# A change to a kernel

A Trainium2 kernel in raw Bass. Each change is traced through the code before it is run; then its result is given, and at the end why.

## The inputs

From the reference program:

~~~python
D_MODEL = 2048
BATCH = 1
SEQ = 256
DEPTH = 2
CHUNK = 64
N_META = 16
ROPE_THETA = 500000.0
NORM_EPS = 1e-5
N_A_LAYERS = DEPTH // 2
N_B_LAYERS = DEPTH - N_A_LAYERS
A_HEADS = 8
A_HEAD_DIM = D_MODEL // (2 * A_HEADS)
A_ROT = A_HEAD_DIM // 4
A_QBLOCK = 128
B_HEAD_DIM = 64
B_Q_HEADS = D_MODEL // B_HEAD_DIM
B_KV_HEADS = 4
B_GROUP = B_Q_HEADS // B_KV_HEADS
B_ROT = B_HEAD_DIM // 4
WINDOW = 128
WINDOW_CHUNKS = WINDOW // CHUNK
DEPTH_2 = 1
Q_BLOCK = 128
SB_HEAD_DIM = 128
SB_WIDTH = D_MODEL // 4
SB_HEADS = SB_WIDTH // SB_HEAD_DIM
FOX_HEAD_DIM = 128
FOX_WIDTH = D_MODEL // 4
FOX_HEADS = FOX_WIDTH // FOX_HEAD_DIM
RWKV_HEAD_DIM = 64
RWKV_WIDTH = D_MODEL // 2
RWKV_HEADS = RWKV_WIDTH // RWKV_HEAD_DIM
DECAY_LORA = 64
AAA_LORA = 64
GATE_LORA = 160
RWKV_IN = 3 * RWKV_WIDTH + DECAY_LORA + AAA_LORA + GATE_LORA
N_BRANCHES = 3
N_IN = 3 * SB_WIDTH + 3 * FOX_WIDTH + FOX_HEADS + RWKV_IN + N_BRANCHES * D_MODEL
D_FF = 4 * D_MODEL
RMS_EPS = 1e-6
def setup_inputs(seed=0):
    out = dict(first_inputs(seed))
    for name, value in second_inputs(seed + 1).items():
        if name != "x":
            out[name + "_2"] = value
    return out
def setup_inputs(seed=0):
    import zlib
    import numpy as np
    out = dict(_drawn_inputs(seed))
    spreads = {}
    factors = {'a_lambda_k2': 3.162,
     'a_subln': 4.431,
     'kv_norm': 8.0,
     'b_norm': 8.0,
     'b_sinks': 8.0,
     'rwkv_k_k_2': 51.884,
     'rwkv_ln_w_2': 2.737,
     'rwkv_ln_b_2': 25.241}
    for name, (base, spread) in spreads.items():
        noise = np.random.default_rng([zlib.crc32(name.encode()), seed]).standard_normal(out[name].shape)
        drawn = base * np.exp(spread * noise) if base else spread * noise
        out[name] = jnp.asarray(drawn.astype(out[name].dtype))
    for name, factor in factors.items():
        out[name] = (out[name] * factor).astype(out[name].dtype)
    return out
~~~

## The kernel

This version passes the check below. Parts that the changes do not touch are left out, as marked.

~~~python
from contextlib import ExitStack
import concourse.bass as bass
import numpy as np
from concourse import mybir
ALU = mybir.AluOpType
ACT = mybir.ActivationFunctionType
F32 = mybir.dt.float32
F32R = mybir.dt.float32r
AX = mybir.AxisListType
D = 2048
SEQ = 256
META = 16
NT = SEQ + META
KT = D // 128
# ... lines 15 to 36 left out
    at, n = {}, 0
    for name, size in sizes:
        at[name] = (n, n + size)
# ... lines 40 to 46 left out
C_AT, C_N = columns([("ident", 128), ("ones", 128), ("hones", 128), ("tri", 128), ("after", 128),
                     ("not_after", 128), ("future", 128), ("id64", 64), ("cent", 64), ("strict", 64), ("incl", 64), ("lev1t", 64)]
                    + [(f"lev{b}", 64) for b in LEVELS]
                    + [("reset", 512), ("cos_a", META + NT), ("sin_a", META + NT), ("cos_b", NT), ("sin_b", NT),
                       ("low", 128), ("high", 128), ("neg", 64), ("sel", 4 * 128)])
class Steps:
    def __init__(self, sem, names):
        self.sem, self.per = sem, len(names)
        self.at_ = {n: k + 1 for k, n in enumerate(names)}
        assert len(self.at_) == self.per
        self.now = 0
    def step(self, name):
        self.now += 1
        if self.at_[name] != self.now:
            raise ValueError(f"step {name} out of order, at {self.now}")
        self.now %= self.per
        return 1
    def at(self, name, i=0):
        return self.at_[name] + self.per * i
# ... lines 66 to 77 left out
def build(nc, w, x, params, consts, lora, rows, out, spill):
    with ExitStack() as ctx:
        def sb(name, shape, dtype=F32):
            return ctx.enter_context(nc.sbuf_tensor(name, shape, dtype))
        def sem(name):
            return ctx.enter_context(nc.semaphore(name))
        raw = sb("raw", [128, 4, 8, 128])
        wh, wl = sb("wh", [128, 2, 16, 128], F32R), sb("wl", [128, 2, 16, 128], F32R)
        C = sb("C", [128, C_N])
        P = sb("P", [128, P_N])
        xT = sb("xT", [128, KT, NT])
        hh, hl = sb("hh", [128, KT, NT], F32R), sb("hl", [128, KT, NT], F32R)
        og = sb("og", [128, KT, NT])
# ... lines 91 to 103 left out
        ps = ctx.enter_context(nc.psum_tensor("ps", [128, 8, 512], F32))
# ... lines 105 to 119 left out
                raise ValueError(f"arena: {at} of {ARENA}")
            return got
        raw_in = [sem(f"raw_in{s}") for s in range(2)]
        hi_done, lo_done, tile_done = sem("hi_done"), sem("lo_done"), sem("tile_done")
        lora_in = sem("lora_in")
# ... lines 125 to 139 stand in the diff
                                 raw[:, 2 * (m % 2):2 * (m % 2) + 2, :, :].rearrange("p a b c -> p (a b c)"),
                                 ACT.Copy)\
                .then_inc(hi_done, 1)
        def tile(pe, phase_name, t, i, per, parts, n, m=128, ready=None, late=()):
            q = FIRST[phase_name] + t
            slot = q % 2
            pe.wait_ge(hi_done, q + 1 + per * i)
            for acc, rh, rl, kts in parts:
                for kt in kts:
# ... lines 149 to 153 left out
                    nc.tensor.matmul(acc[0:m, 0:n], wh[:, slot, kt, 0:m], rh[:, kt, 0:n],
                                     start=(kt == kts[0]), stop=False)
                    nc.tensor.matmul(acc[0:m, 0:n], wh[:, slot, kt, 0:m], rl[:, kt, 0:n],
                                     start=False, stop=False)
            for acc, rh, rl, kts in parts:
                for kt in kts:
                    if kt % 8 == 0:
                        pe.wait_ge(lo_done, 2 * q + kt // 8 + 1 + 2 * per * i)
                    ins = nc.tensor.matmul(acc[0:m, 0:n], wl[:, slot, kt, 0:m], rh[:, kt, 0:n],
                                           start=False, stop=(kt == kts[-1]))
            return ins
        def token_tile(pe, q, ahead, k, accs, rh, rl, late=(), between=None):
            slot = q % 2
            high, low = (x[:, slot, :, :].rearrange("p (k c) n -> p k (c n)", k=4) for x in (wh, wl))
            for steps, count in late:
                pe.wait_ge(steps.sem, count)
            pe.wait_ge(hi_done, q + 1 + ahead)
            for j in range(4):
                for b, acc in enumerate(accs):
                    tokens = slice(128 * b, 128 * b + 128)
                    nc.tensor.matmul(acc, rh[:, 4 * k + j, tokens], high[:, j, :], start=(k == 0 and j == 0),
                                     stop=False)
                    nc.tensor.matmul(acc, rl[:, 4 * k + j, tokens], high[:, j, :], start=False, stop=False)
                if between is not None:
                    between(j)
            for j in range(4):
                if j % 2 == 0:
                    pe.wait_ge(lo_done, 2 * q + j // 2 + 1 + 2 * ahead)
                for b, acc in enumerate(accs):
                    tokens = slice(128 * b, 128 * b + 128)
                    ins = nc.tensor.matmul(acc, rh[:, 4 * k + j, tokens], low[:, j, :], start=False,
# ... lines 185 to 187 left out
        def opening(pe, phase_name, acc, rh, rl, n, split, t=0):
            q = FIRST[phase_name] + t
            pe.wait_ge(hi_done, q + 1)
            for kts in (range(12), range(12, KT)):
                for kt in kts:
                    if kt % split.size == 0:
                        pe.wait_ge(split.V.sem, split.V.at(f"l{kt // split.size}"))
                    nc.tensor.matmul(acc[:, 0:n], wh[:, q % 2, kt, :], rh[:, kt, 0:n], start=(kt == 0), stop=False)
                    nc.tensor.matmul(acc[:, 0:n], wh[:, q % 2, kt, :], rl[:, kt, 0:n], start=False, stop=False)
                for kt in kts:
                    if kt % 8 == 0:
                        pe.wait_ge(lo_done, 2 * q + kt // 8 + 1)
                    ins = nc.tensor.matmul(acc[:, 0:n], wl[:, q % 2, kt, :], rh[:, kt, 0:n], start=False,
                                           stop=(kt == 15))
            return ins
        def opening_two(pe, phase_name, accs, rh, rl, n, split):
            for kts in (range(12), range(12, KT)):
                for t, acc in enumerate(accs):
                    q = FIRST[phase_name] + t
                    pe.wait_ge(hi_done, q + 1)
                    for kt in kts:
                        if t == 0 and kt % split.size == 0:
                            pe.wait_ge(split.V.sem, split.V.at(f"l{kt // split.size}"))
                        nc.tensor.matmul(acc[:, 0:n], wh[:, q % 2, kt, :], rh[:, kt, 0:n], start=(kt == 0), stop=False)
                        nc.tensor.matmul(acc[:, 0:n], wh[:, q % 2, kt, :], rl[:, kt, 0:n], start=False, stop=False)
                    for kt in kts:
                        if kt % 8 == 0:
                            pe.wait_ge(lo_done, 2 * q + kt // 8 + 1)
                        ins = nc.tensor.matmul(acc[:, 0:n], wl[:, q % 2, kt, :], rh[:, kt, 0:n], start=False,
# ... lines 217 to 219 left out
        def opening_by_quarter(pe, phase_name, accs, rh, rl, n, split):
            first_ = FIRST[phase_name]
            def high(t, kts):
                for kt in kts:
                    nc.tensor.matmul(accs[t][:, 0:n], wh[:, (first_ + t) % 2, kt, :], rh[:, kt, 0:n], start=(kt == 0),
                                     stop=False)
                    nc.tensor.matmul(accs[t][:, 0:n], wh[:, (first_ + t) % 2, kt, :], rl[:, kt, 0:n], start=False,
                                     stop=False)
            def low(t, kts):
                q = first_ + t
                for kt in kts:
                    if kt % 8 == 0:
                        pe.wait_ge(lo_done, 2 * q + kt // 8 + 1)
# ... lines 233 to 235 left out
            pe.wait_ge(hi_done, first_ + 1)
# ... lines 237 to 240 left out
            pe.wait_ge(hi_done, first_ + 2)
            high(1, range(8))
            pe.wait_ge(split.V.sem, split.V.at("l2"))
# ... lines 244 to 247 left out
            pe.wait_ge(split.V.sem, split.V.at("l3"))
# ... lines 249 to 252 left out
        def part(pe, phase_name, t, k, acc, rh, rl, n):
            q = FIRST[phase_name] + t
            slot = q % 2
            if k == 0:
                pe.wait_ge(hi_done, q + 1)
            if k < 4:
                for kt in range(4 * k, 4 * k + 4):
                    nc.tensor.matmul(acc[:, 0:n], wh[:, slot, kt, :], rh[:, kt, 0:n], start=(kt == 0), stop=False)
                    ins = nc.tensor.matmul(acc[:, 0:n], wh[:, slot, kt, :], rl[:, kt, 0:n], start=False, stop=False)
            else:
                pe.wait_ge(lo_done, 2 * q + k - 3)
                for kt in range(8 * (k - 4), 8 * (k - 4) + 8):
                    ins = nc.tensor.matmul(acc[:, 0:n], wl[:, slot, kt, :], rh[:, kt, 0:n], start=False,
                                           stop=(kt == 15))
            return ins
# ... lines 268 to 271 left out
        def spin(bank, src, n):
            for _ in range(n):
                nc.tensor.matmul(ps[:, bank, 0:128], src, src, start=True, stop=True)
# ... lines 275 to 492 left out
        class Product:
            def __init__(self, name, units, rhs, n, dst, add, split, after=None):
                self.split, self.after = split, after
                self.units, self.rhs, self.n, self.dst, self.add = units, rhs, n, dst, add
                self.V = phase(name, v=" ".join(f"t{t}" for t in range(8)))["v"]
            def high(self, eng, t, quarters):
                q = FIRST[self.units] + t
                if quarters[0] == 0:
                    eng.wait_ge(hi_done, q + 1)
                for k in quarters:
                    eng.wait_ge(self.split.V.sem, self.split.V.at(f"l{k}"))
                    for kt in range(4 * k, 4 * k + 4):
                        for r in self.rhs:
                            nc.tensor.matmul(ps[:, t, 0:self.n], wh[:, q % 2, kt, :], r[:, kt, 0:self.n],
                                             start=(kt == 0 and r is self.rhs[0]), stop=False)
            def low(self, eng, t, quarters):
                q = FIRST[self.units] + t
                for k in quarters:
                    if k % 2 == 0:
                        eng.wait_ge(lo_done, 2 * q + k // 2 + 1)
                    elif k == 3:
                        eng.wait_ge(lo_done, 2 * q + 2)
                    for kt in range(4 * k, 4 * k + 4):
                        ins = nc.tensor.matmul(ps[:, t, 0:self.n], wl[:, q % 2, kt, :], self.rhs[0][:, kt, 0:self.n],
                                               start=False, stop=(kt == KT - 1))
                return ins
            def ends_two(self, eng):
                eng.wait_ge(SB["v"].sem, SB["v"].at("gate", STEPS_B - 1))
                self.low(eng, 0, range(3))
                self.high(eng, 1, range(3))
                self.low(eng, 1, range(3))
                for t in range(2):
                    self.high(eng, t, range(3, 4))
# ... lines 526 to 547 left out
            def act(self, eng, early=None):
                for t in range(2, 16):
                    round_weights(eng, self.units, t)
                    if early is not None:
                        early.act(eng, t - 2)
                if early is not None:
                    round_weights(eng, self.after, 0)
                    early.act(eng, 14)
                    early.act(eng, 15)
                    round_weights(eng, self.after, 1)
# ... lines 558 to 574 left out
            def dve_early(self, eng, early):
                for t in range(16):
                    eng.wait_ge(tile_done, done(self.units, t))
                    o = self.dst[:, t, 0:self.n]
                    nc.vector.tensor_tensor(o, ps[:, t % 4, 0:self.n], o, ALU.add)\
                        .then_inc(self.V.sem, self.V.step(f"t{t % 8}"))
# ... lines 581 to 587 stand in the diff
            V, sum, n = SI["v"], squares_a[:, 0, 0, :], NT
        factor_a = Factor("factor_a", Tokens, 0, 30)
        SA = phase("attn_a",
                   a="k0 k1 q0 q1 v0 v1 vh0 vh1 vh2 e0 e1 e2 e3 e4 e5 g0 wT g1 sqo root",
                   t="scores vt wt pv osum",
                   v="kshuf ksin kcos kadd qcos qshuf qsin qadd mx0 mx1 mxm nb v0 v vm rr rl n0 w0 n1 w1 nm wm gm0 wTm wTml wTl gm1 sqs "
                     "var rstd o0 o1 og0 og1")
        SN = phase("never", v="zero0 weights0 values0 zero1 weights1 values1 low high")["v"]
# ... lines 596 to 606 left out
        lam_steps = phase("lam", v="prod1 prod2 diff neg", t="sum", a="exp")
# ... lines 608 to 621 left out
        def lam_dve(dve):
            V = lam_steps["v"]
            dve.wait_ge(lam_steps["a"].sem, lam_steps["a"].at("exp"))
            nc.vector.tensor_tensor(st[:, LAM:LAM + 1], st[:, LAM + 4:LAM + 5], st[:, LAM + 3:LAM + 4],
                                           ALU.subtract)\
                .then_inc(V.sem, V.step("diff"))
            dve.wait_ge(V.sem, V.at("diff"))
            nc.vector.tensor_scalar(st[:, LAM:LAM + 1], st[:, LAM:LAM + 1], -LAMBDA_INIT, None, ALU.add)\
# ... lines 630 to 635 stand in the diff
            for n, k in enumerate((0, 2, 3)):
                act.wait_ge(x_in[k], 16)
                for kt in range(4 * k, 4 * k + 4):
                    ins = nc.scalar.activation(hh[:, kt, :], xT[:, kt, :], ACT.Copy, scale=p("a", kt))
# ... lines 640 to 646 stand in the diff
                nc.scalar.activation(squares_a[:, k], xT[:, 4 * k:4 * k + 4, :], ACT.Square)\
                    .then_inc(A.sem, A.step(f"q{k}"))
        def start_dve(dve):
            A, V = SI["a"], SI["v"]
            set_once()
            dve.wait_ge(p_in, 16)
            lam_products(dve)
            def rest(k):
                for kt in range(4 * k, 4 * k + 4):
                    if k == 1 and kt == 4:
                        dve.wait_ge(V.sem, V.at("hi"))
                    elif k != 1 and kt % 2 == 0:
                        dve.wait_ge(A.sem, A.at(f"h{2 * max(k - 1, 0) + kt % 4 // 2}"))
                    ins = nc.vector.scalar_tensor_tensor(out=hl[:, kt, :], in0=xT[:, kt, :], scalar=p("a", kt),
                                                         in1=hh[:, kt, :].bitcast(F32), op0=ALU.mult,
                                                         op1=ALU.subtract)
                ins.then_inc(V.sem, V.step(f"l{k}"))
            rest(0)
            dve.wait_ge(x_in[1], 16)
# ... lines 666 to 680 stand in the diff
                                       ("a2", (V.sem, V.at("a1")), q[:, 0], q[:, 2]),
                                       ("f1", (V.sem, V.at("a2")), q[:, 0, 0:2], q[:, 0, 2:4]),
                                       (f"s{KT - 1}", (V.sem, V.at("f1")), q[:, 0, 0], q[:, 0, 1])):
                dve.wait_ge(*ready)
                nc.vector.tensor_tensor(o, o, i_, ALU.add).then_inc(V.sem, V.step(name))
# ... lines 686 to 695 left out
        def set_once():
            for k, w_ in enumerate(wts):
                nc.vector.tensor_scalar(w_[:, 0:128], og[:, 0, 0:128], 0.0, None, ALU.mult)\
                    .then_inc(SN.sem, SN.step(f"zero{k}"))
                nc.vector.tensor_scalar(wms[k], og[:, 0, 0:NT], 0.0, None, ALU.mult)\
                    .then_inc(SN.sem, SN.step(f"weights{k}"))
                nc.vector.tensor_scalar(vs[k][:, 2, :], og[:, 0, 0:256], 0.0, None, ALU.mult)\
                    .then_inc(SN.sem, SN.step(f"values{k}"))
# ... lines 704 to 719 stand in the diff
            mm(ps[:, 2, 0:NT], c("ones"), fa["sqo"][:, 0, :])\
                .then_inc(T.sem, T.step("osum"))
        def attn_a_pe(pe):
            A, T, V = SA["a"], SA["t"], SA["v"]
            p0, p1, pm = fa["p0"], fa["p1"], fa["pm"]
            freed = ("g0", "g1", "k0", "k1", "q0", "q1", "v0", "v1")
            lower, upper = slice(0, 64), slice(64, 128)
            start_pe(pe)
            for i in range(HEADS_A):
                for t in range(0 if i else 2, 7):
                    acc = ps[:, t % 2, :]
                    pe.wait_ge(A.sem, A.at(freed[t], i if t >= 2 else i - 1))
                    if i == 0 and t < 4:
                        for piece in range(6):
# ... lines 734 to 739 left out
                            ins = part(pe, "a", t, piece, acc, hh, hl, NT)
                        ins.then_inc(tile_done, 1)
                    elif t:
                        if t == 6:
                            attn_a_scores(pe, i, lower, upper)
                        tile(pe, "a", 8 * i + t, 0, 0, [(acc, hh, hl, ALL)], NT).then_inc(tile_done, 1)
                    else:
                        for piece in range(6):
                            if piece == 5:
                                attn_a_sum(pe, i - 1)
                            ins = part(pe, "a", 8 * i, piece, acc, hh, hl, NT)
                        ins.then_inc(tile_done, 1)
                pe.wait_ge(A.sem, A.at("v1", i))
                for piece in range(4):
                    part(pe, "a", 8 * i + 7, piece, ps[:, 1, :], hh, hl, NT)
# ... lines 755 to 762 left out
                for piece in (4, 5):
                    ins = part(pe, "a", 8 * i + 7, piece, ps[:, 1, :], hh, hl, NT)
# ... lines 765 to 777 left out
            spin(4, c("ident"), 4)
            attn_a_sum(pe, HEADS_A - 1)
            spin(4, c("ident"), 4)
# ... lines 781 to 807 left out
        def attn_a_act(act):
            A, T, V = SA["a"], SA["t"], SA["v"]
            for i in range(HEADS_A):
                ends = i == HEADS_A - 1
                for t in range(2):
# ... lines 813 to 821 left out
                    if i == 0 and t:
                        act.wait_ge(factor_a.V.sem, factor_a.V.at("col"))
                        nc.scalar.activation(st[:, A_QS:A_QS + 3], st[:, A_COL:A_COL + 3], ACT.Copy, scale=SCALE_A)\
                            .then_inc(SI["a"].sem, SI["a"].step("qs"))
                        for k in range(2):
                            nc.scalar.activation(st[:, A_NS + k:A_NS + k + 5:2], st[:, A_COL:A_COL + 3], ACT.Copy,
                                                 scale=-SCALE_A)\
                                .then_inc(SI["a"].sem, SI["a"].step(f"ns{k}"))
# ... lines 830 to 888 left out
        def attn_a_dve(dve):
# ... lines 890 to 905 left out
            def turn_q(i):
# ... lines 907 to 909 left out
                dve.wait_ge(A.sem, A.at("q1", i))
# ... lines 911 to 924 left out
            for i in range(HEADS_A):
# ... lines 926 to 931 left out
                dve.wait_ge(SN.sem, SN.at("high"))
# ... lines 933 to 939 left out
                dve.wait_ge(SI["a"].sem, SI["a"].at("ns1"))
# ... lines 941 to 1001 left out
                for d in range(2):
                    dve.wait_ge(V.sem, V.at(f"o{d}", i))
                    nc.vector.scalar_tensor_tensor(
                        out=og[:, 2 * i + d, :], in0=fa["o"][:, d, :], scalar=1.0 - LAMBDA_INIT,
                        in1=fa["ga"][:, d, :], op0=ALU.mult, op1=ALU.mult)\
                        .then_inc(V.sem, V.step(f"og{d}"))
# ... lines 1008 to 1122 left out
        def attn_b_pe(pe):
# ... lines 1124 to 1129 left out
            tile(pe, "b", 0, 0, 0, [(ps[:, 0, :], hh, hl, ALL)], SEQ, ready=split_b).then_inc(tile_done, 1)
            turn_kv(pe)
            pe.wait_ge(SK["a"].sem, SK["a"].at("m11"))
            for s in range(STEPS_B):
# ... lines 1134 to 1147 left out
                if not ends:
                    pe.wait_ge(SQ["a"].sem, SQ["a"].at("q", s))
                    tile(pe, "b", 1 + 2 * s, 0, 0, [(ps[:, 0, :], hh, hl, ALL)], SEQ).then_inc(tile_done, 1)
# ... lines 1151 to 1337 left out
        def zz_pe(pe):
# ... lines 1339 to 1348 left out
            def dense(ts):
                for t in ts:
# ... lines 1351 to 1362 left out
                    if t == 3:
                        opening(pe, "zz", acc, hh, hl, SEQ, Quarters(two.V, "l_"), t).then_inc(tile_done, 1)
# ... lines 1365 to 1374 left out
                    else:
                        tile(pe, "zz", t, 0, 0, [(acc, hh, hl, ALL)], SEQ, m=SMALL.get(t, 128)).then_inc(tile_done, 1)
# ... lines 1377 to 1435 left out
        def zz_act(act):
# ... lines 1437 to 1470 left out
            act.dma_start(spill, xT[:, :, 0:SEQ]).then_inc(x_spilled, 16)
# ... lines 1472 to 1544 left out
        def zz_dve(dve):
# ... lines 1546 to 1624 left out
            def landed(t):
                p_, q = (t - 27) // 3, (t - 27) % 3
                o = tmp["rkv"[q]][:, p_, 1:256]
                dve.wait_ge(SZ.sem, SZ.at(f"z{t}"))
                nc.vector.scalar_tensor_tensor(out=o, in0=ps[:, 6 + t % 2, 0:255], scalar=p("rw", 10 * p_ + q), in1=o,
                                               op0=ALU.mult, op1=ALU.add)\
                    .then_inc(SLZ.sem, SLZ.step(f"l{t - 27}"))
# ... lines 1632 to 1688 left out
        def fill(pe, i, parts):
            for part in parts:
# ... lines 1691 to 1693 left out
                if k == 0:
                    pe.wait_ge(hi_done, q + 1)
                    freed(pe, i, t)
                if t in (4, 15):
# ... lines 1698 to 1710 left out
                    else:
                        pe.wait_ge(lo_done, 2 * q + ob + 1)
# ... lines 1713 to 1726 left out
                else:
                    pe.wait_ge(lo_done, 2 * q + k - 3)
# ... lines 1729 to 1933 left out
        def rwkv_act(act):
# ... lines 1935 to 2023 left out
            nc.scalar.activation(yh[:, 0:6, :], og[:, 8:14, 0:256], ACT.Copy)\
                .then_inc(SY["a"].sem, SY["a"].step("h0"))
            act.wait_ge(V.sem, V.at("gy", ROUNDS - 1))
            nc.scalar.activation(yh[:, 6:8, :], og[:, 14:16, 0:256], ACT.Copy)\
                .then_inc(SY["a"].sem, SY["a"].step("h1"))
        def rwkv_dve(dve):
# ... lines 2030 to 2222 left out
            dve.wait_ge(SY["a"].sem, SY["a"].at("h0"))
            nc.vector.tensor_tensor(yl[:, 0:6, :], og[:, 8:14, 0:256], yh[:, 0:6, :].bitcast(F32), ALU.subtract)\
                .then_inc(SY["v"].sem, SY["v"].step("l0"))
            dve.wait_ge(SY["a"].sem, SY["a"].at("h1"))
            nc.vector.tensor_tensor(yl[:, 6:8, :], og[:, 14:16, 0:256], yh[:, 6:8, :].bitcast(F32), ALU.subtract)\
                .then_inc(SY["v"].sem, SY["v"].step("l1"))
# ... lines 2229 to 2238 left out
        def bc_pe(pe):
            for t in range(10):
# ... lines 2241 to 2244 left out
                tile(pe, "gates", t, 0, 0, [(ps[:, 6 + t % 2, :], hh, hl, ALL)], SEQ).then_inc(tile_done, 1)
            for t in range(8):
# ... lines 2247 to 2254 left out
                pe.wait_ge(hi_done, q + 1)
                pe.wait_ge(SY["v"].sem, SY["v"].at("l1"))
# ... lines 2257 to 2262 left out
                for ob in range(2):
                    pe.wait_ge(lo_done, 2 * q + ob + 1)
# ... lines 2265 to 2268 left out
        def bc_act(act):
# ... lines 2270 to 2283 left out
            act.dma_start(xT[:, :, 0:SEQ], spill).then_inc(x_back, 16)
# ... lines 2285 to 2346 left out
        def mix_pe(pe):
            A, T, V = SX["a"], SX["t"], SX["v"]
            opening_two(pe, "mix_out", (ps[:, 0, :], ps[:, 1, :]), hh, hl, SEQ, split_m)
            for t in range(2, KT):
                if t >= 4:
                    pe.wait_ge(V.sem, V.at(f"g{t - 4}"))
                tile(pe, "mix_out", t, 0, 0, [(ps[:, t % 4, :], hh, hl, ALL)], SEQ).then_inc(tile_done, 1)
            pe.wait_ge(V.sem, V.at(f"s{KT - 1}"))
            spin(5, c("ident"), 3)
            column_sums(pe, fx["sum"], T)
            spin(5, c("ident"), 3)
            pe.wait_ge(V.sem, V.at("col"))
            spread_column(pe, fx["col"], T)
            spin(1, c("ident"), 8)
        def mlp_opening(pe):
            A, V = SX["a"], SX["v"]
            first_ = FIRST["mlp"]
            def high(k):
                pe.wait_ge(A.sem, A.at(f"n{k}"))
                for t in range(2):
                    q = first_ + t
                    pe.wait_ge(hi_done, q + 1)
                    for kt in PIECES[k][0]:
                        nc.tensor.matmul(ps[:, t, 0:SEQ], wh[:, q % 2, kt, :], hh[:, kt, 0:SEQ], start=(kt == 0),
                                         stop=False)
                    pe.wait_ge(lo_done, 2 * q + PIECES[k][0][0] // 8 + 1)
                    for kt in PIECES[k][0]:
                        nc.tensor.matmul(ps[:, t, 0:SEQ], wl[:, q % 2, kt, :], hh[:, kt, 0:SEQ], start=False,
                                         stop=False)
            def low(k):
                pe.wait_ge(V.sem, V.at(f"l{k}"))
                for t in range(2):
                    q = first_ + t
                    for kt in PIECES[k][0]:
                        ins = nc.tensor.matmul(ps[:, t, 0:SEQ], wh[:, q % 2, kt, :], hl[:, kt, 0:SEQ], start=False,
# ... lines 2382 to 2384 left out
            def third(k):
                pe.wait_ge(hi_done, first_ + 3)
                for kt in PIECES[k][0]:
                    for r in (hh, hl):
                        nc.tensor.matmul(ps[:, 6, 0:SEQ], third_h[:, kt, :], r[:, kt, 0:SEQ],
                                         start=(kt == 0 and r is hh), stop=False)
            def third_rest(half):
                pe.wait_ge(lo_done, 2 * (first_ + 2) + half + 1)
                for kt in range(8 * half, 8 * half + 8):
                    ins = nc.tensor.matmul(ps[:, 6, 0:SEQ], third_l[:, kt, :], hh[:, kt, 0:SEQ], start=False,
# ... lines 2395 to 2397 left out
            high(0)
            high(1)
            low(0)
            third(0)
            high(2)
            low(1)
            third(1)
            high(3)
            low(2)
            third(2)
            high(4)
# ... lines 2409 to 2415 left out
        def mix_act(act):
            A, T, V = SX["a"], SX["t"], SX["v"]
            for t in range(KT):
                acc = ps[:, t % 4, 0:SEQ]
                act.wait_ge(tile_done, done("mix_out", t))
                if t < KT - 1:
                    round_weights(act, "mix_out", t + 2)
# ... lines 2423 to 2430 left out
                for j in XG_AT.get(t, ()):
                    if j == 0:
                        act.wait_ge(x_back, 16)
                    nc.scalar.activation(fx["xg"][:, j, :], xT[:, j, 0:SEQ], ACT.Copy, scale=p("mlp_pre", j))\
# ... lines 2435 to 2438 left out
            round_weights(act, "mlp", 1)
            for k in range(len(PIECES)):
                f, n, u_ = piece(k)
                act.wait_ge(V.sem, V.at(f"u{k}"))
                nc.scalar.activation(hh[:, f, 0:SEQ], u_, ACT.Copy)\
# ... lines 2444 to 2450 stand in the diff
                                         ACT.Copy)\
                        .then_inc(hi_done, 1)
        def mix_dve(dve):
            A, T, V = SX["a"], SX["t"], SX["v"]
            a, b = (P_AT[g][0] for g in ("mix_post", "mlp_pre"))
            nc.vector.tensor_tensor(fx["both"], P[:, a:a + KT], P[:, b:b + KT], ALU.mult)\
                .then_inc(V.sem, V.step("both"))
            for t in range(KT):
# ... lines 2459 to 2465 left out
                nc.vector.tensor_scalar(og[:, t, 0:SEQ], ps[:, t % 4, 0:SEQ], p("mix_post", t), None, ALU.mult)\
# ... lines 2467 to 2473 left out
            def both(k):
# ... lines 2475 to 2477 left out
                if k == 3:
                    dve.wait_ge(V.sem, V.at("l1"))
# ... lines 2480 to 2484 left out
            def rest(k):
                f, n, u_ = piece(k)
                dve.wait_ge(A.sem, A.at(f"n{k}"))
                nc.vector.tensor_tensor(hl[:, f, 0:SEQ], u_, hh[:, f, 0:SEQ].bitcast(F32), ALU.subtract)\
# ... lines 2489 to 2495 left out
        SU = phase("mlp", a=" ".join(f"relu{t} hi{t}" for t in range(16)),
                   v=" ".join(f"sq{t} lo{t}" for t in range(16)) + " d0 d1 d2 d3")
        fu = fx
        def mlp_pe(pe):
            A, V = SU["a"], SU["v"]
            def turn_x(k):
                b, f = k % 2, k // 2
                if k < 2:
                    pe.wait_ge(SN2["v"].sem, SN2["v"].at("h3"))
                else:
                    pe.wait_ge(SXT["v"].sem, SXT["v"].at(f"c{k - 2}"))
                for j in range(4):
                    ins = nc.tensor.transpose(ps[:, 4 + b, 128 * j:128 * j + 128],
                                              xT[:, 4 * f + j, 128 * b:128 * b + 128], c("ident"))
                ins.then_inc(SXT["t"].sem, SXT["t"].step(f"x{k}"))
            def body(i):
                for t in range(3 if i == 0 else 0, 16):
# ... lines 2513 to 2516 left out
                    tile(pe, "mlp", t, i, 32, [(ps[:, t % 4, :], hh, hl, ALL)], SEQ).then_inc(tile_done, 1)
                for fb in range(4):
                    accs = [ps[:, 2 * (fb % 2) + b, :] for b in range(2)]
                    pe.wait_ge(V.sem, V.at(f"d{fb - 2}" if fb >= 2 else f"sq{13 + 2 * fb}", i))
                    for k in range(4):
                        hidden = ((A, A.at(f"hi{4 * k + 3}", i)), (V, V.at(f"lo{4 * k + 3}", i)))
                        token_tile(pe, FIRST["mlp"] + 16 + 4 * fb + k, 32 * i, k, accs, gh, gl,
# ... lines 2524 to 2532 left out
        def mlp_act(act):
# ... lines 2534 to 2542 left out
            def body(i):
# ... lines 2544 to 2547 left out
                for t in range(16):
# ... lines 2549 to 2556 left out
                    nc.scalar.activation(gh[:, t, :], fu["r"][:, t % 4, :], ACT.Square)\
                        .then_inc(A.sem, A.step(f"hi{t}"))
# ... lines 2559 to 2580 left out
        def mlp_dve(dve):
            A, V = SU["a"], SU["v"]
            Q, N = SN2["a"], SN2["v"]
            def hidden(t):
                if 2 <= t < 6:
# ... lines 2586 to 2595 left out
                    nc.vector.tensor_tensor(xT[:, f, 0:SEQ], xT[:, f, 0:SEQ], four(4), ALU.add)\
# ... lines 2597 to 2632 left out
            def body(i):
                for t in range(16):
# ... lines 2635 to 2639 left out
                    dve.wait_ge(A.sem, A.at(f"hi{t}", i))
                    dve.wait_ge(V.sem, V.at(f"sq{t}", i))
                    nc.vector.tensor_tensor(gl[:, t, :], sq, gh[:, t, :].bitcast(F32), ALU.subtract)\
# ... lines 2643 to 2664 left out
            dve.wait_ge(O.sem, O.at("q3"))
# ... lines 2666 to 2678 left out
                n = slice(512 * f, 512 * f + 512)
                for b in range(2):
                    ins = nc.vector.scalar_tensor_tensor(out=xt[:, b, n], in0=yg[:, b, n], scalar=fx["col"][:, b:b + 1],
                                                         in1=xt[:, b, n], op0=ALU.mult, op1=ALU.add)
                ins.then_inc(W.sem, W.step(f"o{f}"))
# ... lines 2684 to 2701 stand in the diff
                             w[:, bass.ds(n, 1), :]).then_inc(raw_in[slot // 2], 16)
            with sp.Fori(1, N_TILES // 2) as i:
                for s in range(4):
                    sp.wait_ge(lo_done, 4 * i + s - 3)
                    load(4 * i + s, s)
            for s in range(2 * (N_TILES % 2)):
                sp.wait_ge(lo_done, 4 * (N_TILES // 2) + s - 3)
                load(4 * (N_TILES // 2) + s, s)
            for k in range(4):
                f = slice(512 * k, 512 * k + 512)
                sp.wait_ge(SO["v"].sem, SO["v"].at(f"o{k}"))
                sp.dma_start(out[:, :, f], xt[:, :, f]).then_inc(out_in, 16)
            sp.wait_ge(out_in, 64)
# ... lines 2715 to 2728 left out
        def _(dve):
# ... lines 2730 to 2733 left out
            nc.vector.memset(og[:, 0, 0:NT], 1.0).then_inc(eps_set, 1)
# ... lines 2735 to 2744 left out
            zz_dve(dve)
            rwkv_dve(dve)
            bc_dve(dve)
            mix_dve(dve)
            mlp_dve(dve)
# ... lines 2750 to 2756 stand in the diff
            attn_b_pe(pe)
            b_out.pe(pe)
            zz_pe(pe)
            rwkv_pe(pe)
            bc_pe(pe)
            mix_pe(pe)
            mlp_pe(pe)
        @block.gpsimd
        def _(pool):
            def rest(i, s):
                if s % 2 == 0:
                    pool.wait_ge(hi_done, 2 * i + s // 2 + 1)
                h = slice(8 * (s % 2), 8 * (s % 2) + 8)
                nc.gpsimd.tensor_tensor(wl[:, s // 2, h, :], raw[:, s, :, :],
                                        wh[:, s // 2, h, :].bitcast(F32), ALU.subtract)\
                    .then_inc(lo_done, 1)
            pool.wait_ge(lo_done, 4)
            third_ = (FIRST["mlp"] + 2) // 2
            for low_, high_ in ((1, FIRST["b"] // 2), (FIRST["b"] // 2, third_), (third_ + 1, N_TILES // 2)):
                if low_ == FIRST["b"] // 2:
                    pool.wait_ge(split_b.V.sem, split_b.V.at("l3"))
# ... lines 2778 to 2780 left out
                if high_ == third_:
                    rest(third_, 0)
                    rest(third_, 1)
                    pool.wait_ge(hi_done, 2 * third_ + 2)
                    for s in range(2):
                        h = slice(8 * s, 8 * s + 8)
                        nc.gpsimd.tensor_tensor(third_l[:, h, :], raw[:, 2 + s, :, :], third_h[:, h, :].bitcast(F32),
                                                ALU.subtract)\
                            .then_inc(lo_done, 1)
            for s in range(2 * (N_TILES % 2)):
                rest(N_TILES // 2, s)
def constants():
# ... lines 2793 to 2799 left out
    own, half = row % 64, col[:, 0:64]
    t["id64"], t["strict"], t["incl"] = own == half, own < half, own <= half
    t["cent"] = (own == half) - 1.0 / 64
    for b in LEVELS:
        t[f"lev{b}"] = (own // (2 * b) == half // (2 * b)) & ((own // b) % 2 == 0) & ((half // b) % 2 == 1)
    t["lev1t"] = (own // 2 == half // 2) & (own % 2 == 1) & (half % 2 == 0)
    t["reset"] = np.broadcast_to(np.arange(512) % 64 != 0, (128, 512))
    pos = np.concatenate([np.arange(SEQ) + META, np.arange(META)]).astype(np.float32)
    for name, dim in (("a", 32), ("b", 16)):
# ... lines 2809 to 2811 left out
        for r in range(0, 128, 64 if name == "b" else 128):
            half = dim // 2
            cos[r:r + half] = cos[r + half:r + dim] = np.cos(ang)
            sin[r:r + half], sin[r + half:r + dim] = -np.sin(ang), np.sin(ang)
# ... lines 2816 to 2818 left out
    t["high"] = np.broadcast_to(q >= 64, (128, 128))
# ... lines 2820 to 2844 left out
        for part in (1, 0, 2, 3):
# ... lines 2846 to 2939 left out
    arrays = {"weights": tiles, "tokens": np.ascontiguousarray(x), "params": p, "consts": constants(),
              "lora": lora, "rows": np.repeat(w["norm_mlp_post_2"].reshape(1, D), 128, axis=0)}
# ... lines 2942 to 2948 left out
~~~

## The check

Each version is built for the chip and then run in the instruction-level simulator with its race detector on. The run must end, and the outputs must be finite and agree with the reference within bounds. A version can fail by a data race, a semaphore race, a deadlock, NaN or inf, wrong values, a read of memory that it has not written, or a refusal by the build. The simulator fills memory that was never written with NaN and refuses most reads of bytes that still belong to an earlier tile.

## Change 1, to the kernel above

~~~diff
--- before.py
+++ after.py
@@ -125,15 +125,22 @@
         x_in, p_in, cp_in, out_in = [sem(f"x_in{k}") for k in range(4)], sem("p_in"), sem("cp_in"), sem("out_in")
         x_spilled, x_back, row_in = sem("x_spilled"), sem("x_back"), sem("row_in")
         eps_set = sem("eps_set")
+        first_half_in = sem("first_half_in")
         def phase(name, **steps):
             return {e: Steps(sem(f"{name}_{e}"), s.split()) for e, s in steps.items()}
         def done(phase_name, t, i=0, per=0):
             return FIRST[phase_name] + t + 1 + per * i
+        def landed(m):
+            return 32 * (m // 2 + 1) - (16 if m % 2 == 0 else 0)
+        def load_tokens(eng, k):
+            eng.dma_start(xT[:, 4 * k:4 * k + 4, :], x[:, 4 * k:4 * k + 4, :]).then_inc(x_in[k], 16)
+        def load_weights(eng, s, landed_):
+            eng.dma_start(raw[:, s, :, :].rearrange("p a b -> p (a b)"), w[:, s, :]).then_inc(landed_, 16)
         def round_weights(act, phase_name, t, i=0, per=0):
             m = FIRST[phase_name] + t
             if m >= N_TILES:
                 return
-            act.wait_ge(raw_in[m % 2], 32 * (m // 2 + 1) + 16 * per * i)
+            act.wait_ge(raw_in[m % 2], landed(m) + 16 * per * i)
             if m >= 2:
                 act.wait_ge(tile_done, m - 1 + per * i)
             nc.scalar.activation(wh[:, m % 2, :, :].rearrange("p a b -> p (a b)"),
@@ -581,7 +588,7 @@
                     if t:
                         early.dve(eng, t - 1)
                 early.dve(eng, 15)
-        SI = phase("start", a="h0 h1 h2 h3 h4 h5 q0 q1 q2 q3 qs ns0 ns1",
+        SI = phase("start", a="h0 h1 half h2 h3 h4 h5 q0 q1 q2 q3 qs ns0 ns1",
                    v=f"l0 hi l1 l2 l3 a0 a1 a2 f1 s{KT - 1} rs ck cm sk sm")
         squares_a = arena[:, ARENA - 16 * NT:ARENA].rearrange("p (k a n) -> p k a n", k=4, a=4)
         class Tokens:
@@ -630,6 +637,10 @@
                 .then_inc(V.sem, V.step("neg"))
         def start_act(act):
             A = SI["a"]
+            load_tokens(act, 0)
+            load_tokens(act, 1)
+            load_tokens(act, 3)
+            load_weights(act, 3, raw_in[1])
             act.wait_ge(eps_set, 7)
             nc.scalar.activation(st[:, 63:64], eps[:, 3:4], ACT.Square)
             act.wait_ge(p_in, 16)
@@ -640,7 +651,10 @@
                     if kt % 2:
                         ins.then_inc(A.sem, A.step(f"h{2 * n + kt % 4 // 2}"))
                 if k == 0:
-                    round_weights(act, "a", 0)
+                    act.wait_ge(first_half_in, 16)
+                    nc.scalar.activation(wh[:, 0, 0:8, :], raw[:, 0, :, :], ACT.Copy).then_inc(A.sem, A.step("half"))
+                    act.wait_ge(raw_in[0], landed(0))
+                    nc.scalar.activation(wh[:, 0, 8:16, :], raw[:, 1, :, :], ACT.Copy).then_inc(hi_done, 1)
             round_weights(act, "a", 1)
             act.wait_ge(x_in[1], 16)
             for k in range(4):
@@ -666,15 +680,21 @@
             for kt in range(4, 8):
                 ins = nc.vector.tensor_scalar(hh[:, kt, :], xT[:, kt, :], p("a", kt), None, ALU.mult)
             ins.then_inc(V.sem, V.step("hi"))
+            def remainder(s):
+                h = slice(8 * (s % 2), 8 * (s % 2) + 8)
+                nc.vector.tensor_tensor(wl[:, s // 2, h, :], raw[:, s, :, :], wh[:, s // 2, h, :].bitcast(F32),
+                                        ALU.subtract)\
+                    .then_inc(lo_done, 1)
+            dve.wait_ge(A.sem, A.at("half"))
+            remainder(0)
+            dve.wait_ge(hi_done, 1)
+            remainder(1)
             rest(1)
             rest(2)
             rest(3)
-            for s in range(4):
-                h = slice(8 * (s % 2), 8 * (s % 2) + 8)
-                dve.wait_ge(hi_done, s // 2 + 1)
-                nc.vector.tensor_tensor(wl[:, s // 2, h, :], raw[:, s, :, :], wh[:, s // 2, h, :].bitcast(F32),
-                                        ALU.subtract)\
-                    .then_inc(lo_done, 1)
+            dve.wait_ge(hi_done, 2)
+            remainder(2)
+            remainder(3)
             q = squares_a
             for name, ready, o, i_ in (("a0", (A.sem, A.at("q1")), q[:, 0], q[:, 1]),
                                        ("a1", (A.sem, A.at("q3")), q[:, 2], q[:, 3]),
@@ -704,16 +724,58 @@
             nc.vector.memset(ps[0:64, 4:6, 80:BLOCK1], NEG).then_inc(SN.sem, SN.step("low"))
             nc.vector.memset(ps[0:64, 4:6, BLOCK1 + 208:META_Q], NEG).then_inc(SN.sem, SN.step("high"))
         def start_pe(pe):
-            V = SI["v"]
-            for t, k in ((0, 0), (0, 1), (0, 2), (0, 3), (1, 0), (1, 1), (0, 4), (0, 5), (1, 2), (1, 3), (1, 4),
-                         (1, 5)):
-                if k < 4:
-                    pe.wait_ge(V.sem, V.at(f"l{k}"))
-                ins = part(pe, "a", t, k, ps[:, t, :], hh, hl, NT)
-                if t == 0 and k < 3:
-                    spin(3, og[:, 0, 0:128], (5, 3, 3)[k])
-                if k == 5:
-                    ins.then_inc(tile_done, 1)
+            A, V = SI["a"], SI["v"]
+            accs = ps[:, 0, 0:NT], ps[:, 1, 0:NT]
+            def high(t, k):
+                for kt in range(4 * k, 4 * k + 4):
+                    nc.tensor.matmul(accs[t], wh[:, t, kt, :], hh[:, kt, :], start=(kt == 0), stop=False)
+            def token_rest(t, k):
+                for kt in range(4 * k, 4 * k + 4):
+                    ins = nc.tensor.matmul(accs[t], wh[:, t, kt, :], hl[:, kt, :], start=False,
+                                           stop=(t == 0 and kt == 15))
+                return ins
+            def weight_rest(t, k):
+                for kt in range(4 * k, 4 * k + 4):
+                    ins = nc.tensor.matmul(accs[t], wl[:, t, kt, :], hh[:, kt, :], start=False,
+                                           stop=(t == 1 and kt == 15))
+                return ins
+            pe.wait_ge(A.sem, A.at("half"))
+            high(0, 0)
+            pe.wait_ge(V.sem, V.at("l0"))
+            token_rest(0, 0)
+            pe.wait_ge(V.sem, V.at("hi"))
+            high(0, 1)
+            spin(3, og[:, 0, 0:128], 2)
+            pe.wait_ge(lo_done, 1)
+            weight_rest(0, 0)
+            weight_rest(0, 1)
+            pe.wait_ge(hi_done, 1)
+            pe.wait_ge(A.sem, A.at("h3"))
+            high(0, 2)
+            pe.wait_ge(lo_done, 2)
+            weight_rest(0, 2)
+            pe.wait_ge(A.sem, A.at("h5"))
+            high(0, 3)
+            weight_rest(0, 3)
+            pe.wait_ge(V.sem, V.at("l1"))
+            token_rest(0, 1)
+            pe.wait_ge(hi_done, 2)
+            for k in range(4):
+                high(1, k)
+            token_rest(1, 0)
+            token_rest(1, 1)
+            pe.wait_ge(V.sem, V.at("l2"))
+            token_rest(0, 2)
+            pe.wait_ge(V.sem, V.at("l3"))
+            token_rest(0, 3).then_inc(tile_done, 1)
+            token_rest(1, 2)
+            token_rest(1, 3)
+            pe.wait_ge(lo_done, 3)
+            weight_rest(1, 0)
+            weight_rest(1, 1)
+            pe.wait_ge(lo_done, 4)
+            weight_rest(1, 2)
+            weight_rest(1, 3).then_inc(tile_done, 1)
         def attn_a_sum(pe, i):
             T, V = SA["t"], SA["v"]
             pe.wait_ge(V.sem, V.at("sqs", i))
@@ -2444,7 +2506,7 @@
                     .then_inc(A.sem, A.step(f"n{k}"))
                 if k == 1:
                     m = FIRST["mlp"] + 2
-                    act.wait_ge(raw_in[m % 2], 32 * (m // 2 + 1))
+                    act.wait_ge(raw_in[m % 2], landed(m))
                     act.wait_ge(tile_done, done("bc", 7))
                     nc.scalar.activation(third_h.rearrange("p a b -> p (a b)"),
                                          raw[:, 2 * (m % 2):2 * (m % 2) + 2, :, :].rearrange("p a b c -> p (a b c)"),
@@ -2684,18 +2746,11 @@
         block = ctx.enter_context(nc.Block())
         @block.sync
         def _(sp):
-            def tokens(k):
-                sp.dma_start(xT[:, 4 * k:4 * k + 4, :], x[:, 4 * k:4 * k + 4, :]).then_inc(x_in[k], 16)
-            def weights(s):
-                sp.dma_start(raw[:, s, :, :].rearrange("p a b -> p (a b)"), w[:, s, :]).then_inc(raw_in[s // 2], 16)
             sp.dma_start(P[:, :], params).then_inc(p_in, 16)
-            tokens(0)
-            weights(0)
-            weights(1)
-            for k in range(1, 4):
-                tokens(k)
-            weights(2)
-            weights(3)
+            load_weights(sp, 0, first_half_in)
+            load_weights(sp, 1, raw_in[0])
+            load_tokens(sp, 2)
+            load_weights(sp, 2, raw_in[1])
             sp.dma_start(C[:, :], consts).then_inc(cp_in, 16)
             def load(n, slot):
                 sp.dma_start(raw[:, slot, :, :].rearrange("p a b -> p (a b)").unsqueeze(1),
@@ -2750,7 +2805,7 @@
         @block.tensor
         def _(pe):
             pe.wait_ge(eps_set, 7)
-            spin(3, og[:, 0, 0:128], 30)
+            spin(3, og[:, 0, 0:128], 20)
             attn_a_pe(pe)
             a_out.pe(pe)
             kv_pe(pe)
~~~

### Trace

1. The diff, in order.
 - Semaphore `first_half_in` is added, with helpers `landed`, `load_tokens` and `load_weights`. `round_weights` now waits `landed(m)` on `raw_in[m % 2]`.
 - Phase `start` gains step `half` between `h1` and `h2`.
 - `start_act` issues four DMAs: tokens 0, 1, 3 and `raw` slot 3. It rounds tile 0 in halves.
 - `start_dve` moves the `wl` remainders of tile 0 before `rest(1)`; tile 1's follow `rest(3)`.
 - `start_pe` is rewritten on PSUM banks 0 and 1, with one spin on bank 3.
 - `mix_act` waits `landed(m)` for `third_h`.
 - The sync engine issues slot 0 to `first_half_in`, slot 1 to `raw_in[0]`, tokens 2, then slot 2 to `raw_in[1]`.
 - The warm-up spin falls from 30 to 20.

2. Counts of `raw_in`. Slot 0's first load goes to `first_half_in`, so `raw_in[0]` gets 16 from the start, then 32 per trip of `load(4 * i + s, s)`. `landed(0)` = 32 - 16 = 16, `landed(2)` = 64 - 16 = 48, `landed(4)` = 80. Totals after trips 0, 1, 2 are 16, 48, 80. For odd m, `raw_in[1]` gets slot 2 (sync queue) and slot 3 (scalar queue): `landed(1)` = 32, `landed(3)` = 64. The totals agree to the last tile, and the `third_h` wait uses the same formula.

3. Names and step order. ACT takes k = 0, 2, 3: `h0 h1`, then `half`, then `h2 h3 h4 h5`; this matches the phase string. DVE order is `l0 hi l1 l2 l3`; the remainders increment `lo_done` only. `zz_dve` has its own `landed(t)`, but that is local to that function, so `round_weights` still sees the outer one. No clash.

4. Does PE read operands before they are written?
 - `high(0, 0)` after `half` = 3: `hh` 0..3 come from `h0 h1`, `wh[:, 0, 0:8]` from `half`.
 - `high(0, 1)` after `hi`: `hh` 4..7 from DVE.
 - `weight_rest(0, 0..1)` after `lo_done` 1: `wl[:, 0, 0:8]`.
 - `high(0, 2)` after `hi_done` 1 and `h3`; `weight_rest(0, 2)` after `lo_done` 2; `high(0, 3)` after `h5`.
 - Tile 1's highs follow `hi_done` 2, token rests follow `l1`, `l2`, `l3`, weight rests follow `lo_done` 3 and 4.
 Every operand has its writer waited on.

5. Accumulation groups. Bank 0 starts at `high(0, 0)` kt 0 and stops at `token_rest(0, 3)` kt 15, which is the last matmul on it and carries `tile_done`. Bank 1 starts at `high(1, 0)` and stops at `weight_rest(1, 3)`. All 48 matmuls are present for each tile (16 high, 16 token rest, 16 weight rest). Different banks, so one start does not clear the other's bits.

6. Reuse of `wh` and `wl`. Tile 2's rounding needs `tile_done` 1, and PE had waited `lo_done` 2 before that, so DVE's reads of `wh[:, 0]` are over. Tile 3 needs `tile_done` 2, behind `lo_done` 4. The general pool starts after `lo_done` 4 too. These close.

7. Is there a cycle? ACT's `half` needs only DMAs, `eps_set` and `p_in`; DVE's `half` wait needs ACT steps preceding nothing of DVE's later work; PE waits only on those. ACT's `round_weights(act, "a", 1)` has m = 1, no `tile_done` wait. Nothing waits backward.

8. Reuse of `raw` slots in the first trip. The sync loop at i = 1 runs `sp.wait_ge(lo_done, 4 * i + s - 3)`, giving 1, 2, 3, 4 for s = 0..3. For s = 0, `lo_done` 1 comes from `remainder(0)`, which is behind `half`, so both readers of slot 0 are finished. The bytes of slot 0 are safe. Slot 1 needs `lo_done` 2, behind `hi_done` 1, also safe.

9. Does the semaphore of that same load stay ordered with ACT's wait? `load(4, 0)` does `.then_inc(raw_in[slot // 2], 16)`, that is `raw_in[0]` += 16. ACT's wait is `act.wait_ge(raw_in[0], landed(0))`, value 16, placed after `half` in ACT's program.
 - Before the change, `lo_done` 1 required `hi_done` 1, which followed ACT's wait for 32 on `raw_in[0]`. So `load(4, 0)` could not add before that wait was met.
 - Now the chain is `first_half_in` 16, ACT `half`, DVE `remainder(0)`, `lo_done` 1, `load(4, 0)`. DVE's other waits ahead of it are `eps_set`, `p_in`, `h0`, `h1`, `x_in[1]` and `half`; the `lam` steps there wait for nothing. None involves slot 1's landing or ACT's wait.
 So two DMAs, slot 1's first load and slot 0's second load, can be in flight on `raw_in[0]` together.

10. Can the sync queue order them? Both are issued there, slot 1 first. The Trainium skill's DMA page says completion is not FIFO per issuing engine, and that two in-flight DMAs sharing one semaphore can fill a count early from partial engine completions. So 16 may be made of increments from `load(4, 0)` while parts of `raw[:, 1]` have not landed; ACT would then round stale bytes into `wh[:, 0, 8:16, :]`. The printed lines close this nowhere.

11. The same question elsewhere. On `raw_in[1]`, `load(6, 2)` needs `lo_done` 3, which is `remainder(2)` behind `hi_done` 2, behind ACT's wait for 32; the two first loads are both needed for 32. In later trips the pool's `rest(i, 0)` waits `hi_done` for the whole tile before freeing slot 0. Only the split of tile 0 opens the gap. The token semaphores `x_in[k]` have one DMA each, and `first_half_in` has one.

12. Weighing. Arithmetic, operands, slots and step counts hold. The fault is at the first tile: the wait for 16 on `raw_in[0]` can be met by either of two unordered increments. That follows from the dependency structure on every schedule, though on timings where slot 1 lands promptly the values come out right. A detector that takes DMAs of one queue as ordered could let it by. The forecast is a semaphore race reported on `raw_in[0]`, ahead of any data error that it could produce.

Verdict before the run: it fails with a semaphore race (chance of passing: 21 in 100).

### Result

The version failed with a semaphore race.

~~~text
SemaphoreRace: SP (I-72) increments semaphore 100:raw_in0 from 16 to 32 and is not ordered after Activation (I-133)'s wait for it >= 16, which can be met by SP (I-54) (incremented it to 16) and also by this update: on hardware the wait may pass after either.
~~~

## Trying a fix

Step 9 found it: I-72 is `load(4, 0)`, I-54 is slot 1's first load, and I-133 is the wait for `landed(0)` = 16. The sync queue must not issue I-72 before that wait has passed; `hi_done` 1 proves this, leaving `remainder(0)` early.

~~~diff
--- before.py
+++ after.py
@@ -2756,4 +2756,5 @@
                 sp.dma_start(raw[:, slot, :, :].rearrange("p a b -> p (a b)").unsqueeze(1),
                              w[:, bass.ds(n, 1), :]).then_inc(raw_in[slot // 2], 16)
+            sp.wait_ge(hi_done, 1)
             with sp.Fori(1, N_TILES // 2) as i:
                 for s in range(4):
~~~

`hi_done` 1 follows ACT's wait, so every refill is issued after it and no count changes. Everything printed that ACT needs for `hi_done` 1 is issued before the new wait, so no cycle appears. On `raw_in[1]`, `lo_done` 3 already lies behind ACT's wait for 32. The remaining risk is a second fault in the new start order or in a left-out line; the printed waits show none. Chance of passing: 90 in 100.

The patched version passed the check.

The run confirms that `hi_done` 1 before the loop cures the race with no deadlock; the patched version was not run on a chip. The cause's "must not issue I-72 before that wait has passed" is too strict: ordering its increment after the counted one also suffices. The patch gives up overlap between slot 0's second load and slot 1's first. A semaphore for slot 1's first load alone, with the counts of `landed` for later even tiles 16 lower, would keep it.

## Why change 1 failed

The rule is the check's: an increment that a wait does not count is safe if ordered after the wait or after the increments it counted. Before the change, `hi_done` 1 gave the first order, as `lo_done` 1 came behind it. The Trainium skill's DMA page supplies the danger: two in-flight DMAs on one semaphore can fill a count early, so a chip could round `raw[:, 1]` before it has fully landed (not run).

The trace in hindsight. The forecast of the trace was right. Step 9 decided it, and step 10 supplied the DMA rule. Step 12 left open whether a detector takes DMAs of one queue as ordered; the message, which pairs two SP updates, settles that it does not here. Step 9 rested on the unprinted `lam_products` for the "lam steps", and step 11 on the left-out loop body around the pool's `rest`. The patched version passed, so the check found no second fault behind the first.

To carry over. When a change splits a load so that a slot is freed before the other half's wait has passed, check whether the freed slot's next DMA increments the semaphore which that wait counts; if so, order that increment after the wait or after the increments that the wait counts, or give the other half's first load its own semaphore too.
